# A change to a kernel

A Trainium2 kernel in Tile for eight cores. Each change is traced through the code before it is run; then its result is given, and at the end why.

## The inputs

From the reference program:

~~~python
D_MODEL = 1024
BATCH = 1
SEQ = 1024
DEPTH = 1
CHUNK = 64
Q_BLOCK = 128
EPS = 1e-6
MLSTM_HEADS = 4
MLSTM_HD = D_MODEL // MLSTM_HEADS
MLSTM_W = MLSTM_HEADS * MLSTM_HD
CONV_K = 4
DIFF_HEADS = 8
DIFF_HD = D_MODEL // (2 * DIFF_HEADS)
DIFF_W = DIFF_HEADS * 2 * DIFF_HD
RET_HEADS = 4
RET_HD = D_MODEL // RET_HEADS
RET_W = RET_HEADS * RET_HD
FFN_HIDDEN = -(-8 * D_MODEL // (3 * 256)) * 256
IN_SIZES = (MLSTM_W, MLSTM_W, MLSTM_W, MLSTM_W, MLSTM_HEADS, MLSTM_HEADS,
            DIFF_W, DIFF_W, DIFF_W,
            RET_W, RET_W, RET_W, RET_W,
            3 * D_MODEL)
N_IN = sum(IN_SIZES)
kernel_name = "hybrid_mlstm_diffattn_retention_block"
_drawn_inputs = setup_float32
def setup_float32(seed: int = 0) -> dict:
    key = jax.random.key(0)
    ks = jax.random.split(key, 16)
    f32 = jnp.float32
    def nrm(kk, shape, scale):
        return jax.random.normal(kk, shape, f32) * scale
    x = nrm(ks[0], (BATCH, SEQ, D_MODEL), 1.0)
    norm_gains = 1.0 + nrm(ks[1], (DEPTH, 4, D_MODEL), 0.05)
    w_in = nrm(ks[2], (DEPTH, D_MODEL, N_IN), D_MODEL ** -0.5)
    mlstm_conv = nrm(ks[3], (DEPTH, CONV_K, 2 * MLSTM_W), CONV_K ** -0.5)
    f_bias = jnp.broadcast_to(jnp.linspace(3.0, 6.0, MLSTM_HEADS, dtype=f32), (DEPTH, MLSTM_HEADS))
    i_bias = jnp.zeros((DEPTH, MLSTM_HEADS), f32)
    mlstm_gate_bias = jnp.stack([i_bias, f_bias], axis=1) + nrm(ks[4], (DEPTH, 2, MLSTM_HEADS), 0.1)
    diff_lambda = nrm(ks[5], (DEPTH, 4, DIFF_HD), 0.1)
    diff_subln = 1.0 + nrm(ks[6], (DEPTH, 2 * DIFF_HD), 0.05)
    w_mlstm_out = nrm(ks[7], (DEPTH, MLSTM_W, D_MODEL), MLSTM_W ** -0.5)
    w_diff_out = nrm(ks[8], (DEPTH, DIFF_W, D_MODEL), DIFF_W ** -0.5)
    w_ret_out = nrm(ks[9], (DEPTH, RET_W, D_MODEL), RET_W ** -0.5)
    w_out = nrm(ks[10], (DEPTH, D_MODEL, D_MODEL), D_MODEL ** -0.5)
    w_ffn_in = nrm(ks[11], (DEPTH, D_MODEL, 2 * FFN_HIDDEN), D_MODEL ** -0.5)
    w_ffn_out = nrm(ks[12], (DEPTH, FFN_HIDDEN, D_MODEL), FFN_HIDDEN ** -0.5)
    return {"x": x, "norm_gains": norm_gains, "w_in": w_in, "mlstm_conv": mlstm_conv,
            "mlstm_gate_bias": mlstm_gate_bias, "diff_lambda": diff_lambda,
            "diff_subln": diff_subln, "w_mlstm_out": w_mlstm_out, "w_diff_out": w_diff_out,
            "w_ret_out": w_ret_out, "w_out": w_out, "w_ffn_in": w_ffn_in,
            "w_ffn_out": w_ffn_out}
def setup_float32(seed=0):
    import zlib
    import numpy as np
    out = dict(_drawn_inputs(seed))
    spreads = {}
    factors = {}
    for name, (base, spread) in spreads.items():
        noise = np.random.default_rng([zlib.crc32(name.encode()), seed]).standard_normal(out[name].shape)
        drawn = base * np.exp(spread * noise) if base else spread * noise
        out[name] = __import__('jax').numpy.asarray(drawn.astype(out[name].dtype))
    for name, factor in factors.items():
        out[name] = (out[name] * factor).astype(out[name].dtype)
    return out
def setup_inputs():
    return {k: jnp.asarray(v).astype(jnp.bfloat16) for k, v in setup_float32(0).items()}
~~~

## The kernel

This version passes the check below.

~~~python
from contextlib import ExitStack
import ml_dtypes
import numpy as np
import concourse.bass as bass
from concourse import mybir
from concourse.kernels.custom_comms.mesh import tile_mesh_alltoall_device
from concourse.libnrt import PhysicalAddress
from concourse.replica_groups import get_dma_mask_from_physical, logical_to_physical_core_id
F32 = mybir.dt.float32
BF16 = mybir.dt.bfloat16
ALU = mybir.AluOpType
ACT = mybir.ActivationFunctionType
AX = mybir.AxisListType
D = 1024
S = 1024
P = 128
KB = D // P
NT = S // P
HID = 2816
EPS = 1e-6
GROUPS = [list(range(8))]
LAM_INIT = 0.2
NSC = 16
RT = 2.0 ** -6 / (256.0 * EPS) ** 0.5
def input_shard_spec():
    return {}
def _tables():
    sc = np.zeros((8, P, NSC), np.float32)
    for c in range(8):
        m = c < 4
        sc[c, :, 0] = 1.0 if m else 0.0
        sc[c, :, 1] = 0.0 if m else 1.0
        sc[c, :, 2] = 0.0 if m else 20.0
        sc[c, :, 3] = 0.0 if m else 8.0 * RT
        sc[c, :, 4] = 8.0 * RT if m else 0.0
        gam = 1.0 - 2.0 ** (-5.0 - (c - 4))
        sc[c, :, 5] = 0.0 if m else np.log(gam / (1.0 - gam))
        sc[c, :, 6] = 0.5 if m else 0.0
        sc[c, :, 7] = 0.0 if m else 0.5
        sc[c, :, 8] = -np.log(16.0)
        sc[c, :, 9] = 2.0 ** -6 if m else 0.0
        sc[c, :, 10] = np.log(2.0 ** -12)
    pos = np.arange(S)
    ka = np.zeros((8, 64, S), np.float32)
    qa = np.zeros((8, 64, S), np.float32)
    bd = np.zeros((8, 2, P, P), np.float32)
    q = np.arange(P)[:, None]
    k = np.arange(P)[None, :]
    for c in range(8):
        s = 2.0 ** -(c + 1)
        ka[c, 0] = s * (pos // P) * P
        ka[c, 1] = s * (pos % P)
        ka[c, 2] = 1.0
        ka[c, 3] = 1.0
        ka[c, 32] = 1.0
        qa[c, 0] = 1.0
        qa[c, 1] = 1.0
        qa[c, 2] = -s * (pos // P) * P
        qa[c, 3] = -s * (pos % P)
        cor = np.where(k > q, -2.0 * s * (k - q), 0.0)
        cor = np.where((k // 64) <= (q // 64), cor, -1e30)
        bd[c, 0] = cor
        bd[c, 1] = cor.T
    bf = ml_dtypes.bfloat16
    return sc, ka.astype(bf), qa.astype(bf), bd.astype(bf), np.eye(P).astype(bf)
def kernel(tc, ins, outs):
    nc = tc.nc
    with ExitStack() as es:
        _emit(tc, nc, ins, outs[0], es)
def _emit(tc, nc, ins, out, es):
    sc_np, ka_np, qa_np, bd_np, id_np = _tables()
    sc_d = nc.inline_tensor(sc_np)
    ka_d = nc.inline_tensor(ka_np)
    qa_d = nc.inline_tensor(qa_np)
    bd_d = nc.inline_tensor(bd_np)
    id_d = nc.inline_tensor(id_np)
    x = ins["x"][0]
    gains = ins["norm_gains"][0]
    w_in = ins["w_in"][0]
    conv = ins["mlstm_conv"][0]
    gbias = ins["mlstm_gate_bias"][0]
    dlam = ins["diff_lambda"][0]
    subln = ins["diff_subln"]
    w_outs = [ins["w_mlstm_out"][0], ins["w_diff_out"][0], ins["w_ret_out"][0]]
    w_out = ins["w_out"][0]
    w_f1 = ins["w_ffn_in"][0]
    w_f2 = ins["w_ffn_out"][0]
    pid = nc.partition_id()
    half = pid // 4
    head = pid % 4
    const = es.enter_context(tc.sbuf_pool(name="const", bufs=1))
    mem = es.enter_context(tc.sbuf_pool(name="mem", bufs=1))
    work = es.enter_context(tc.sbuf_pool(name="work", bufs=2))
    psum = es.enter_context(tc.psum_pool(name="psum", bufs=1))
    def at(kb, shape, dt, name):
        return mem.tile(shape, dt, name=name, offset=int(kb * 1024))
    turn = {"a": 0, "b": 0, "c": 0}
    def bank(kind, first, count, banks):
        n = turn[kind]
        turn[kind] += 1
        return psum.tile([P, 512 * banks], F32, name=f"ps{kind}{n}", offset=2048 * (first + n % count * banks))
    def big():
        return bank("a", 0, 2, 2)
    def single():
        return bank("c", 0, 4, 1)
    def small():
        return bank("b", 4, 4, 1)
    eng = mybir.EngineType
    es.enter_context(tc.manual_schedule(engines={eng.PE, eng.SP}))
    xts = []
    for t in range(NT):
        xt = at(131 + 2 * t, [P, D], BF16, f"x{t}")
        nc.sync.dma_start(out=xt[:], in_=x[t * P:(t + 1) * P, :])
        xts.append(xt)
    ident = const.tile([P, P], BF16, name="ident")
    nc.scalar.dma_start(out=ident[:], in_=id_d[:, :])
    gr = const.tile([32, P], BF16, name="gr")
    nc.scalar.dma_start(out=gr[:], in_=gains.rearrange("g (k p) -> (g k) p", p=P))
    def cols(dst, c0, n):
        nc.sync.dma_start(out=dst, in_=w_in[:, bass.ds(c0, n)].rearrange("(k p) n -> p k n", p=P))
    wdk = at(88.75, [P, KB, 2, P], BF16, "wdk")
    cols(wdk[:, :, 1, :], pid * 128 + 5128, 128)
    cols(wdk[:, :, 0, :], pid * 128 + 4104, 128)
    wqk = at(24, [P, KB, 2, 256], BF16, "wqk")
    lbase = pid * 256 + half * 6152
    cols(wqk[:, :, 1, :], lbase + 1024, 256)
    sc = const.tile([P, NSC], F32, name="sc")
    nc.sync.dma_start(out=sc[:], in_=sc_d[bass.ds(pid, 1), :, :].rearrange("o p n -> p (o n)"))
    cvr = const.tile([8, 256], BF16, name="cvr")
    nc.sync.dma_start(out=cvr[0:4, :], in_=conv[:, bass.ds(head * 256, 256)])
    nc.sync.dma_start(out=cvr[4:8, :], in_=conv[:, bass.ds(head * 256 + 1024, 256)])
    kaug = [at(92.75 + 2 * c, [P, S], BF16, f"kaug{c}") for c in range(2)]
    qaug = [at(96.75 + 2 * c, [P, S], BF16, f"qaug{c}") for c in range(2)]
    for c in range(2):
        lo = 64 if c == 0 else 0
        nc.sync.dma_start(out=kaug[c][lo:lo + 64, :], in_=ka_d[bass.ds(pid, 1), :, :].rearrange("o r s -> (o r) s"))
        nc.sync.dma_start(out=qaug[c][lo:lo + 64, :], in_=qa_d[bass.ds(pid, 1), :, :].rearrange("o r s -> (o r) s"))
    bd = const.tile([P, 2, P], BF16, name="bd")
    nc.sync.dma_start(out=bd[:], in_=bd_d[bass.ds(pid, 1), :, :, :].rearrange("o c p n -> p (o c) n"))
    cols(wqk[:, :, 0, :], lbase, 256)
    wvg = at(80.5, [P, KB, 516], BF16, "wvg")
    for i in range(3):
        cols(wvg[:, :, i * P:(i + 1) * P], pid * 128 + 11272 + 1024 * i, 128)
    cols(wvg[:, :, 384:512], pid * 128 + 6152, 128)
    wg = const.tile([P, KB, 8], BF16, name="wg")
    nc.sync.dma_start(out=wg[:], in_=w_in[:, 4096:4104].rearrange("(k p) n -> p k n", p=P))
    gbt = const.tile([P, 8], BF16, name="gbt")
    nc.sync.dma_start(out=gbt[:], in_=gbias.rearrange("a o -> (a o)").partition_broadcast(P))
    wvo = at(32, [P, KB, 2, 256], BF16, "wvo")
    cols(wvo[:, :, 0, :], lbase + 2048, 256)
    cols(wvo[:, :, 1, :], lbase + 3072, 256)
    lamt = const.tile([P, 4, 64], BF16, name="lamt")
    nc.sync.dma_start(out=lamt[:], in_=dlam.rearrange("a b -> (a b)").partition_broadcast(P))
    sub = const.tile([P, 1], BF16, name="sub")
    nc.sync.dma_start(out=sub[:], in_=subln.rearrange("o e -> e o"))
    slots = [0, 8, 16, 163, 24, 56, 64, 80.5, 32, 40, 48, 72, 155, 131, 139, 147]
    ring = []
    for b in (0, 2, 1):
        ring += [(w_outs[b], n * 512, 512) for n in range(2)]
    ring += [(w_out, n * 512, 512) for n in range(2)]
    for c0 in range(0, HID, 512):
        ring += [(w_f1, c0, min(512, HID - c0)), (w_f1, HID + c0, min(512, HID - c0))]
    nk2 = HID // P
    for k0 in range(0, nk2, 4):
        ring.append((None, k0, min(4, nk2 - k0)))
    wr = []
    def issue(upto):
        while len(wr) < min(upto, len(ring)):
            n = len(wr)
            w, c0, wd = ring[n]
            t = at(slots[n % len(slots)], [P, KB * 512], BF16, f"wr{n}")
            if w is None:
                v = t[:].rearrange("p (k n) -> p k n", n=1024)
                nc.sync.dma_start(out=v[:, 0:wd, :], in_=w_f2[c0 * P:(c0 + wd) * P, :].rearrange("(k p) n -> p k n", p=P))
            else:
                v = t[:].rearrange("p (k n) -> p k n", n=512)
                nc.sync.dma_start(out=v[:, :, 0:wd], in_=w[:, c0:c0 + wd].rearrange("(k p) n -> p k n", p=P))
            wr.append(v)
    used = [0]
    def done(n):
        used[0] += n
        if used[0] > 1:
            issue(len(slots) + used[0])
    issue(4)
    g1b = const.tile([P, D], BF16, name="g1b")
    nc.sync.dma_start(out=g1b[:], in_=gains[1, :].partition_broadcast(P))
    g3b = const.tile([P, D], BF16, name="g3b")
    nc.sync.dma_start(out=g3b[:], in_=gains[3, :].partition_broadcast(P))
    xo = const.tile([P, D], BF16, name="xo")
    nc.sync.dma_start(out=xo[:], in_=x[bass.ds(pid * P, P), :])
    mhalf = const.tile([P, 8], F32, name="mhalf")
    ones = const.tile([P, P], F32, name="ones")
    tri = const.tile([P, P], F32, name="tri")
    idf = const.tile([P, P], F32, name="idf")
    vd = at(100.75, [P, NT, 132], BF16, "vd")
    nm = at(102.875, [P, NT, P], BF16, "nm")
    gT = const.tile([P, 32], F32, name="gT")
    hT = at(40, [P, KB, S], BF16, "hT")
    ss = const.tile([P, NT], F32, name="ss")
    def rsqrt(dst, src, scale, eps_):
        n = src.shape[-1]
        nc.vector.tensor_scalar(dst, src, scale, eps_, ALU.mult, ALU.add)
        nc.gpsimd.tensor_tensor(dst, dst, mhalf[:, 0:n], ALU.pow)
    def sq(t, on_act):
        jk = at(56 + 2 * t, [P, D], BF16, f"junk{t}")
        if on_act:
            nc.scalar.activation(jk[:], xts[t][:], ACT.Square, accum_out=ss[:, t:t + 1])
        else:
            nc.vector.tensor_tensor_reduce(
                out=jk[:], in0=xts[t][:], in1=xts[t][:], scale=1.0, scalar=0.0,
                op0=ALU.mult, op1=ALU.add, accum_out=ss[:, t:t + 1])
    def scale_x(t, e):
        e.tensor_scalar(xts[t][:], xts[t][:], ss[:, t:t + 1], None, ALU.mult)
    def tr_x(g):
        for k in range(KB):
            ps = small()
            psb = ps[:].bitcast(BF16)
            for j in range(4):
                nc.tensor.transpose(psb[:, j * P:(j + 1) * P], xts[g * 4 + j][:, k * P:(k + 1) * P], ident[:])
            dst = hT[:, k, g * 512:(g + 1) * 512]
            if k % 2 == 1:
                nc.scalar.mul(dst, psb[:, 0:512], gT[:, k:k + 1])
            else:
                nc.vector.tensor_scalar(dst, psb[:, 0:512], gT[:, k:k + 1], None, ALU.mult)
    def proj_half(ps, w, n):
        for k in range(KB):
            nc.tensor.matmul(ps, w(k), hT[:, k, n * 512:(n + 1) * 512], start=(k == 0), stop=(k == KB - 1))
    def diff_qk(n, which):
        sl_ = slice(n * 512, (n + 1) * 512)
        ps = small()
        proj_half(ps[:], lambda k: wdk[:, k, which, :], n)
        if which == 1:
            nc.scalar.copy(kaug[0][0:64, sl_], ps[0:64, :])
            nc.vector.tensor_copy(kaug[1][64:128, sl_], ps[64:128, :])
        else:
            nc.scalar.mul(qaug[0][0:64, sl_], ps[0:64, :], 0.125)
            nc.vector.tensor_scalar(qaug[1][64:128, sl_], ps[64:128, :], 0.125, None, ALU.mult)
    def warm(n, w, r):
        ps = small()
        for _ in range(n):
            nc.tensor.matmul(ps[:, 0:512], w, r, start=True, stop=True)
    with tc.manual_schedule(engines={eng.Activation, eng.DVE, eng.Pool}):
        nc.gpsimd.memset(mhalf[:], -0.5)
        nc.gpsimd.memset(nm[:], 0.0)
        nc.gpsimd.memset(ones[:], 1.0)
        nc.gpsimd.memset(vd[:, :, 128:132], 1.0)
        nc.gpsimd.affine_select(out=tri[:], in_=ones[:], pattern=[[1, P]], compare_op=ALU.is_ge,
                                fill=0.0, base=0, channel_multiplier=-1)
        nc.gpsimd.tensor_copy(idf[:], ident[:])
        gps = small()
        gpsb = gps[:].bitcast(BF16)
        warm(5, nm[:, 0, :], nm[:, 0:4, :].rearrange("p a b -> p (a b)"))
        nc.tensor.transpose(gpsb[:, 0:32], gr[:], ident[0:32, 0:32])
        warm(14, nm[:, 0, :], nm[:, 0:4, :].rearrange("p a b -> p (a b)"))
        sq(0, True)
        sq(1, False)
        sq(2, True)
        sq(3, False)
        rsqrt(ss[:, 0:4], ss[:, 0:4], 1.0 / D, EPS)
        for t in range(4):
            scale_x(t, nc.vector)
        nc.vector.tensor_copy(gT[:], gpsb[:, 0:32])
        sq(4, True)
        sq(5, False)
        sq(6, True)
        sq(7, True)
        tr_x(0)
        rsqrt(ss[:, 4:8], ss[:, 4:8], 1.0 / D, EPS)
        for t in range(4, 8):
            scale_x(t, nc.vector)
        diff_qk(0, 1)
        diff_qk(0, 0)
        tr_x(1)
    gi = const.tile([P, NT, 2], F32, name="gi")
    bias = const.tile([P, 2], F32, name="bias")
    lf = const.tile([P, NT], F32, name="lf")
    lt = const.tile([P, NT], F32, name="lt")
    pre = const.tile([P, NT + 1], F32, name="pre")
    Fc = const.tile([P, NT], F32, name="Fc")
    uc = const.tile([P, NT], F32, name="uc")
    ub = const.tile([P, NT], F32, name="ub")
    mc = const.tile([P, NT], F32, name="mc")
    enm = const.tile([P, NT], F32, name="enm")
    c8 = const.tile([NT, P], F32, name="c8")
    pm = const.tile([P, NT + 1], F32, name="pm")
    tl = const.tile([P, NT], F32, name="tl")
    Mb = at(121, [P, S], F32, "Mb")
    one = ones[:, 0:1]
    nc.gpsimd.tensor_copy(wvg[:, :, 512:513], wg[:, :, bass.ds(head, 1)])
    nc.gpsimd.tensor_copy(wvg[:, :, 513:514], wg[:, :, bass.ds(head + 4, 1)])
    for i in range(2):
        nc.gpsimd.tensor_copy(bias[:, i:i + 1], gbt[:, bass.ds(head + 4 * i, 1)])
    nc.gpsimd.tensor_scalar(bias[:], bias[:], sc[:, 0:1], None, ALU.mult)
    nc.gpsimd.tensor_add(bias[:, 1:2], bias[:, 1:2], sc[:, 5:6])
    nc.gpsimd.memset(pre[:, 0:1], 0.0)
    nc.gpsimd.memset(pm[:, 0:1], 0.0)
    rows = {}
    def row_a():
        nc.vector.tensor_scalar(lf[:], gi[:, :, 1], sc[:, 0:1], bias[:, 1:2], ALU.mult, ALU.add)
        nc.scalar.activation(lt[:], lf[:], ACT.Abs)
        nc.scalar.activation(lt[:], lt[:], ACT.Exp, scale=-1.0)
        nc.scalar.activation(lt[:], lt[:], ACT.Ln, bias=1.0)
        nc.vector.scalar_tensor_tensor(out=lf[:], in0=lf[:], scalar=0.0, in1=lt[:], op0=ALU.min, op1=ALU.subtract)
        nc.vector.tensor_tensor_scan(out=pre[:, 1:NT + 1], data0=one.to_broadcast([P, NT]), data1=lf[:], initial=0.0,
                                     op0=ALU.mult, op1=ALU.add)
        nc.vector.tensor_scalar(uc[:], gi[:, :, 0], sc[:, 0:1], bias[:, 0:1], ALU.mult, ALU.add)
    def row_b():
        ps = small()
        nc.tensor.matmul(ps[:, 0:NT], tri[:], lf[:], start=True, stop=False)
        nc.tensor.matmul(ps[:, 0:NT], ones[:], pre[:, 0:NT], start=False, stop=True)
        nc.vector.tensor_sub(uc[:], uc[:], ps[:, 0:NT])
        nc.vector.tensor_copy(Fc[:], ps[:, 0:NT])
    def row_c():
        ps = small()
        nc.tensor.matmul(ps[0:NT, 0:P], uc[:], idf[:], start=True, stop=True)
        nc.vector.tensor_tensor_scan(out=c8[:], data0=one[0:NT].to_broadcast([NT, P]), data1=ps[0:NT, 0:P], initial=0.0,
                                     op0=ALU.mult, op1=ALU.max)
        nc.vector.tensor_scalar(ub[:], uc[:], -float(np.log(16.0)), None, ALU.add)
    def row_d():
        mb = [small(), small()]
        for j in range(NT):
            nc.tensor.matmul(mb[j // 4][:, j % 4 * P:(j % 4 + 1) * P], idf[0:NT, j:j + 1].to_broadcast([NT, P]), c8[:], start=True, stop=True)
        ps = small()
        nc.tensor.matmul(ps[:, 0:NT], c8[:], idf[0:NT, 0:NT], start=True, stop=True)
        mv = [m[:].rearrange("p (j n) -> p j n", n=P) for m in mb]
        for n in range(2):
            nc.vector.tensor_copy(tl[:, n * 4:n * 4 + 4], mv[n][:, :, P - 1])
        nc.vector.tensor_tensor_scan(out=pm[:, 1:NT + 1], data0=tl[:], data1=tl[:], initial=0.0, op0=ALU.max, op1=ALU.max)
        for n in range(2):
            nc.vector.tensor_tensor(Mb[:, n * 512:(n + 1) * 512].rearrange("p (j n) -> p j n", n=P), mv[n],
                                    pm[:, n * 4:n * 4 + 4].unsqueeze(2).to_broadcast([P, 4, P]), ALU.max)
        nc.vector.tensor_tensor(mc[:], ps[:, 0:NT], pm[:, 0:NT], ALU.max)
        nc.vector.tensor_add(mc[:], mc[:], Fc[:])
        nc.scalar.activation(enm[:], mc[:], ACT.Exp, scale=-2.0, bias=sc[:, 10:11])
    taps = const.tile([P, 2, 2, 4], F32, name="taps")
    cps = small()
    cpsb = cps[:].bitcast(BF16)
    for h in range(2):
        nc.tensor.transpose(cpsb[:, h * 8:(h + 1) * 8], cvr[:, h * P:(h + 1) * P], ident[0:8, 0:8])
    nc.vector.tensor_scalar(taps[:].rearrange("p a b c -> p (a b c)"), cpsb[:, 0:16], sc[:, 6:7], None, ALU.mult)
    nc.vector.tensor_scalar(taps[:, :, :, 3], taps[:, :, :, 3], sc[:, 7:8], None, ALU.add)
    lp = const.tile([P, 2, 64], F32, name="lp")
    nc.gpsimd.tensor_mul(lp[:], lamt[:, 0:4:2, :], lamt[:, 1:4:2, :])
    ls = const.tile([P, 2], F32, name="ls")
    nc.vector.reduce_sum(ls[:], lp[:], AX.X)
    nc.scalar.activation(ls[:], ls[:], ACT.Exp)
    nlam = const.tile([P, 1], F32, name="nlam")
    nc.vector.tensor_scalar(nlam[:], ls[:, 1:2], ls[:, 0:1], -LAM_INIT, ALU.subtract, ALU.add)
    sub8 = const.tile([P, 1], F32, name="sub8")
    nc.vector.tensor_scalar(sub8[:], sub[:], 1.0 - LAM_INIT, None, ALU.mult)
    lin = {}
    def lin_qk(b, h):
        raw = at(72 + 2.25 * h, [P, S + 4], BF16, f"raw{b}{h}")
        nc.gpsimd.memset(raw[:, 0:4], 0.0)
        acc = at(56 + 4 * h, [P, S], F32, f"acc{b}{h}")
        for n in range(2):
            ps = small()
            proj_half(ps[:], lambda k: wqk[:, k, b, h * P:(h + 1) * P], n)
            nc.scalar.copy(raw[:, 4 + n * 512:516 + n * 512], ps[:])
            nc.scalar.mul(acc[:, n * 512:(n + 1) * 512], ps[:], taps[:, h, b, 3:4])
        for j in range(3):
            nc.vector.scalar_tensor_tensor(out=acc[:], in0=raw[:, j + 1:j + 1 + S], scalar=taps[:, h, b, j:j + 1],
                                           in1=acc[:], op0=ALU.mult, op1=ALU.add)
        lin[b, h] = acc
    def lin_act(b, h):
        acc = lin[b, h]
        th = at(64 + 4 * h, [P, S], F32, f"th{b}{h}")
        nc.scalar.activation(th[:], acc[:], ACT.Tanh, scale=sc[:, 0:1], bias=sc[:, 2:3])
        dst = at(104.875 + 4 * b + 2 * h, [P, S], BF16, f"lin{b}{h}")
        nc.vector.scalar_tensor_tensor(out=dst[:], in0=th[:], scalar=1.0, in1=acc[:], op0=ALU.add, op1=ALU.mult)
        lin[b, h] = dst
    tgs = at(156, [P, NT, 384], BF16, "tgs")
    def vd_gates(t):
        pg, pv = small(), small()
        for k in range(KB):
            h = hT[:, k, t * P:(t + 1) * P]
            nc.tensor.matmul(pg[:, 0:384], h, wvg[:, k, 0:384], start=(k == 0), stop=(k == KB - 1))
            nc.tensor.matmul(pv[:, 0:130], h, wvg[:, k, 384:514], start=(k == 0), stop=(k == KB - 1))
        nc.vector.tensor_copy(vd[:, t, 0:P], pv[:, 0:128])
        nc.vector.tensor_copy(gi[:, t, :], pv[:, 128:130])
        nc.scalar.activation(tgs[:, t, :], pg[:, 0:384], ACT.Tanh, scale=0.5)
    vl = at(112.875, [P, NT, 260], BF16, "vl")
    nc.vector.tensor_copy(vl[:, :, 256:257], sc[:, 9:10].to_broadcast([P, NT, 1]))
    og = at(117, [P, NT, 256], BF16, "og")
    vops = {}
    def lin_vo_half(t, g):
        if g == 0:
            vops[t] = small()
        ps = vops[t]
        for k in range(g * 4, g * 4 + 4):
            nc.tensor.matmul(ps[:], hT[:, k, t * P:(t + 1) * P], wvo[:, k, :, :].rearrange("p a b -> p (a b)"),
                             start=(k == 0), stop=(k == KB - 1))
        if g == 0:
            return
        nc.scalar.copy(vl[:, t, 0:256], ps[:, 0:256])
        tz = at(76.5 + t % 2, [P, 256], F32, f"tz{t}")
        nc.scalar.activation(tz[:], ps[:, 256:512], ACT.Tanh, scale=0.5)
        zz = at(78.5 + t % 2, [P, 256], F32, f"zz{t}")
        nc.vector.tensor_scalar(zz[:], ps[:, 256:512], sc[:, 3:4], sc[:, 4:5], ALU.mult, ALU.add)
        nc.vector.scalar_tensor_tensor(out=og[:, t, :], in0=tz[:], scalar=1.0, in1=zz[:], op0=ALU.add, op1=ALU.mult)
    mrow = [96, 32]
    def row_max(i, c):
        ps = big()
        w = (i + 1) * P
        for n in range(0, w, 512):
            e = min(n + 512, w)
            last = e == w
            nc.tensor.matmul(ps[:, n:e], qaug[c][:, i * P:(i + 1) * P], kaug[c][:, n:e], start=True, stop=not last)
            if last:
                nc.tensor.matmul(ps[:, i * P:w], ident[:], bd[:, 0, :], start=False, stop=True)
        nc.vector.tensor_reduce(nm[:, i, mrow[c]:mrow[c] + 1], ps[:, 0:w], AX.X, ALU.max, negate=True)
    def max_rows(g):
        ps = small()
        for j in range(4):
            nc.tensor.matmul(ps[:, j * P:(j + 1) * P], nm[:, g * 4 + j, :], ident[:], start=True, stop=True)
        nc.vector.tensor_copy(qaug[0][96:97, g * 512:(g + 1) * 512], ps[96:97, :])
        nc.scalar.copy(qaug[1][32:33, g * 512:(g + 1) * 512], ps[32:33, :])
    def chunks(j):
        a = j * P
        r = []
        while a < S:
            e = min(S, (a // 512 + 1) * 512)
            r.append((a, e))
            a = e
        return r
    poff = [0.25 * sum(NT - i for i in range(j)) for j in range(NT)]
    pd = [[None] * NT, [None] * NT]
    pl = [None] * NT
    def diff_scores(j, c):
        ps = big()
        for a, e in chunks(j):
            first = a == j * P
            nc.tensor.matmul(ps[:, a:e], kaug[c][:, j * P:(j + 1) * P], qaug[c][:, a:e], start=True, stop=not first)
            if first:
                nc.tensor.matmul(ps[:, a:a + P], ident[:], bd[:, 1, :], start=False, stop=True)
        pd[c][j] = at(131 + 9 * c + poff[j], [P, S - j * P], BF16, f"pd{c}_{j}")
        nc.scalar.activation(pd[c][j][:], ps[:, j * P:S], ACT.Exp)
    def lin_scores(j):
        ps = big()
        for a, e in chunks(j):
            for h in range(2):
                nc.tensor.matmul(ps[:, a:e], lin[1, h][:, j * P:(j + 1) * P], lin[0, h][:, a:e], start=(h == 0), stop=(h == 1))
        wt = at(158 + 2 * (j % 2), [P, S], BF16, f"wt{j}")
        dg = work.tile([P, P], F32, name="dg")
        nc.vector.tensor_scalar(dg[:], Mb[:, j * P:(j + 1) * P], uc[:, j:j + 1], 0.0, ALU.subtract, ALU.max)
        nc.scalar.activation(dg[:], dg[:], ACT.Exp, scale=-1.0, bias=sc[:, 8:9])
        nc.gpsimd.affine_select(out=wt[:, j * P:(j + 1) * P], in_=dg[:], pattern=[[1, P]], compare_op=ALU.is_ge,
                                fill=0.0, base=0, channel_multiplier=-1)
        if j < NT - 1:
            nc.scalar.activation(wt[:, (j + 1) * P:S], Mb[:, (j + 1) * P:S], ACT.Exp, scale=-1.0, bias=ub[:, j:j + 1])
        pl[j] = at(149 + poff[j], [P, S - j * P], BF16, f"pl{j}")
        nc.vector.tensor_mul(pl[j][:], ps[:, j * P:S], wt[:, j * P:S])
    sd = at(125, [P, NT, P], BF16, "sd")
    oa = at(88.75, [P, NT, P], F32, "oa")
    so_d = const.tile([P, NT], F32, name="so_d")
    dparts = {}
    def diff_values(i):
        ps = single()
        for c in range(2):
            for j in range(i + 1):
                nc.tensor.matmul(ps[:, c * 256:c * 256 + 129], pd[c][j][:, (i - j) * P:(i - j + 1) * P], vd[:, j, 0:129],
                                 start=(j == 0), stop=(j == i))
        rr = work.tile([P, 2], F32, name=f"rr{i % 2}")
        nc.vector.reciprocal(rr[:], ps[:, 0:512].rearrange("p (c n) -> p c n", c=2)[:, :, 128])
        o1 = work.tile([P, P], F32, name=f"o1{i % 2}")
        nc.vector.tensor_scalar(rr[:, 1:2], rr[:, 1:2], nlam[:], None, ALU.mult)
        nc.scalar.mul(o1[:], ps[:, 256:384], rr[:, 1:2])
        dparts[i] = (ps, rr, o1)
    def diff_fin(i):
        ps, rr, o1 = dparts[i]
        nc.vector.scalar_tensor_tensor(out=oa[:, i, :], in0=ps[:, 0:128], scalar=rr[:, 0:1], in1=o1[:], op0=ALU.mult, op1=ALU.add)
        jk = work.tile([P, P], BF16, name="jk2")
        nc.scalar.activation(jk[:], oa[:, i, :], ACT.Square, accum_out=so_d[:, i:i + 1])
    hds = [None] * 4
    def diff_norm(g):
        s2 = slice(g * 2, g * 2 + 2)
        rsqrt(so_d[:, s2], so_d[:, s2], 1.0 / P, EPS)
    def diff_scale(g):
        hd = work.tile([P, 2, P], BF16, name=f"hd{g % 2}")
        for d in range(2):
            nc.scalar.mul(hd[:, d, :], oa[:, g * 2 + d, :], so_d[:, g * 2 + d:g * 2 + d + 1])
        hds[g] = hd
    def diff_transpose(g):
        tp = single()
        tpb = tp[:].bitcast(BF16)
        for j in range(2):
            nc.tensor.transpose(tpb[:, j * P:(j + 1) * P], hds[g][:, j, :], ident[:])
        nc.vector.tensor_scalar(sd[:, g * 2:g * 2 + 2, :].rearrange("p a b -> p (a b)"), tpb[:, 0:256], sub8[:], None, ALU.mult)
    sl = at(127, [P, NT, 256], BF16, "sl")
    hms = [None] * NT
    parts = {}
    def lin_values(i):
        ps = small()
        for j in range(i + 1):
            nc.tensor.matmul(ps[:, 0:257], pl[j][:, (i - j) * P:(i - j + 1) * P], vl[:, j, 0:257],
                             start=(j == 0), stop=(j == i))
        dn = work.tile([P, 1], F32, name="dn")
        nc.vector.tensor_scalar(dn[:], ps[:, 256:257], ps[:, 256:257], enm[:, i:i + 1], ALU.mult, ALU.max)
        jk = work.tile([P, 256], BF16, name="jk3")
        so = work.tile([P, 1], F32, name=f"so2{i % 2}")
        nc.scalar.activation(jk[:], ps[:, 0:256], ACT.Square, scale=RT, accum_out=so[:])
        nc.gpsimd.tensor_add(so[:], so[:], dn[:])
        nc.gpsimd.tensor_tensor(so[:], so[:], mhalf[:, 0:1], ALU.pow)
        parts[i] = (ps, so)
    def lin_fin(i):
        ps, so = parts[i]
        hm = const.tile([P, 256], BF16, name=f"hm{i % 4}")
        nc.vector.scalar_tensor_tensor(out=hm[:], in0=ps[:, 0:256], scalar=so[:], in1=og[:, i, :], op0=ALU.mult, op1=ALU.mult)
        hms[i] = hm
    def lin_transpose(i):
        tp = single()
        tpb = tp[:].bitcast(BF16)
        for d in range(2):
            for h in range(2):
                o = (d * 2 + h) * P
                nc.tensor.transpose(tpb[:, o:o + P], hms[i + d][:, h * P:(h + 1) * P], ident[:])
        nc.scalar.copy(sl[:, i:i + 2, :].rearrange("p a b -> p (a b)"), tpb[:, 0:512])
    rd = const.tile([P, 8, P], BF16, name="rd")
    rl = const.tile([P, 8, 256], BF16, name="rl")
    tgr = const.tile([P, 8, 384], BF16, name="tgr")
    gate = const.tile([1, 8], BF16, name="gate")
    if True:
        diff_qk(1, 1)
        diff_qk(1, 0)
        lin_qk(1, 0)
        vd_gates(0)
        lin_act(1, 0)
        row_max(0, 0)
        vd_gates(1)
        row_max(0, 1)
        lin_qk(1, 1)
        row_max(1, 0)
        vd_gates(2)
        lin_act(1, 1)
        row_max(1, 1)
        vd_gates(3)
        row_max(2, 0)
        row_max(2, 1)
        lin_qk(0, 0)
        row_max(3, 0)
        vd_gates(4)
        lin_act(0, 0)
        row_max(3, 1)
        vd_gates(5)
        row_max(4, 0)
        lin_qk(0, 1)
        issue(5)
        max_rows(0)
        row_max(4, 1)
        vd_gates(6)
        lin_act(0, 1)
        row_max(5, 0)
        vd_gates(7)
        row_a()
        tile_mesh_alltoall_device(tc, tgr[:], tgs[:], replica_groups=GROUPS)
        issue(8)
        row_max(5, 1)
        lin_vo_half(0, 0)
        row_max(6, 0)
        lin_vo_half(0, 1)
        row_max(6, 1)
        lin_vo_half(1, 0)
        row_max(7, 0)
        lin_vo_half(1, 1)
        row_max(7, 1)
        row_b()
        lin_vo_half(2, 0)
        max_rows(1)
        lin_vo_half(2, 1)
        row_c()
        lin_vo_half(3, 0)
        diff_scores(0, 0)
        row_d()
        lin_vo_half(3, 1)
        diff_scores(0, 1)
        for t in range(4, 8):
            lin_scores(2 * (t - 4))
            lin_vo_half(t, 0)
            diff_scores(t - 3, 0)
            diff_scores(t - 3, 1)
            lin_vo_half(t, 1)
            lin_scores(2 * (t - 4) + 1)
        issue(12)
        hs = ExitStack()
        heads = hs.enter_context(tc.collective(replica_groups=GROUPS, shared_outs=[rl[:], rd[:]], sems=2))
        A2A = "R P S F -> S P R F"
        hs.enter_context(tc.manual_schedule(engines={eng.Activation, eng.DVE, eng.Pool}))
        lin_values(0)
        diff_scores(5, 0)
        diff_scores(5, 1)
        lin_values(1)
        diff_scores(6, 0)
        diff_scores(6, 1)
        lin_values(2)
        lin_fin(0)
        diff_scores(7, 0)
        diff_scores(7, 1)
        lin_values(3)
        lin_fin(1)
        diff_values(0)
        lin_values(4)
        lin_fin(2)
        lin_transpose(0)
        diff_fin(0)
        lin_values(5)
        lin_fin(3)
        diff_values(1)
        lin_values(6)
        lin_fin(4)
        diff_fin(1)
        lin_transpose(2)
        lin_values(7)
        lin_fin(5)
        diff_values(2)
        lin_transpose(4)
        lin_fin(6)
        diff_fin(2)
        diff_values(3)
        lin_fin(7)
        lin_transpose(6)
        heads.remote_dma_broadcast_einops(rl[:], sl[:], remote_sem=heads.sems[0], rearrange=A2A)
        diff_norm(0)
        diff_values(4)
        diff_fin(3)
        diff_norm(1)
        diff_scale(0)
        diff_fin(4)
        diff_values(5)
        diff_transpose(0)
        diff_scale(1)
        diff_fin(5)
        diff_norm(2)
        diff_values(6)
        diff_transpose(1)
        diff_fin(6)
        diff_values(7)
        diff_scale(2)
        diff_fin(7)
        diff_transpose(2)
        diff_norm(3)
        heads.wait_inc(heads.sems[0], 16, acquire=[rl[:]])
        nc.sync.dma_start(out=gate[:], in_=rl[0:1, 0, 0:8])
        issue(13)
        diff_scale(3)
        yb = at(92.75, [P, 3, D], BF16, "yb")
        yT = at(98.75, [P, KB, P], BF16, "yT")
        def branch(b, lhs, w0, between=None):
            for n in range(2):
                w = wr[w0 + n]
                ps = small()
                for k in range(KB):
                    if between and (n, k) == (1, 3):
                        between()
                    nc.tensor.matmul(ps[:], lhs(k), w[:, k, :], start=(k == 0), stop=(k == KB - 1))
                done(1)
                nc.vector.scalar_tensor_tensor(
                    out=yb[:, b, n * 512:(n + 1) * 512].rearrange("p (c n) -> p c n", n=P),
                    in0=tgr[:, n * 4:n * 4 + 4, b * P:(b + 1) * P], scalar=1.0,
                    in1=ps[:].rearrange("p (c n) -> p c n", n=P), op0=ALU.add, op1=ALU.mult)
        def diff_end():
            diff_transpose(3)
            heads.remote_dma_broadcast_einops(rd[:], sd[:], remote_sem=heads.sems[1], rearrange=A2A)
            heads.wait_inc(heads.sems[1], 16, acquire=[rd[:]])
            nc.sync.dma_start(out=gate[:], in_=rd[0:1, 0, 0:8])
        branch(0, lambda k: rl[:, k // 2, (k % 2) * P:(k % 2 + 1) * P], 0, diff_end)
        hs.close()
        branch(2, lambda k: rl[:, 4 + k // 2, (k % 2) * P:(k % 2 + 1) * P], 2)
        branch(1, lambda k: rd[:, k, :], 4)
        for n in range(2):
            ps = small()
            for kk in range(4):
                k = n * 4 + kk
                for m, b in enumerate((0, 2, 1)):
                    nc.tensor.matmul(ps[:, kk * P:(kk + 1) * P], yb[:, b, k * P:(k + 1) * P], ident[:], start=(m == 0), stop=(m == 2))
            f = nc.scalar.mul if n == 0 else nc.vector.tensor_scalar_mul
            f(yT[:, n * 4:(n + 1) * 4, :].rearrange("p a b -> p (a b)"), ps[:], 0.5)
        njk = [0]
        def sumsq(dst, src, eng):
            njk[0] += 1
            jk = at(100.75 + njk[0] % 4, [P, 512], BF16, f"jks{njk[0]}")[:, 0:src.shape[-1]]
            if eng == 0:
                nc.scalar.activation(jk, src, ACT.Square, accum_out=dst)
            else:
                nc.vector.tensor_tensor_reduce(out=jk, in0=src, in1=src, scale=1.0, scalar=0.0, op0=ALU.mult, op1=ALU.add, accum_out=dst)
        def rstd(parts, name):
            r = work.tile([P, 1], F32, name=name)
            nc.vector.tensor_scalar(r[:], parts[:, 0:1], 1.0 / D, EPS, ALU.mult, ALU.add)
            for i in range(1, parts.shape[-1]):
                nc.vector.tensor_scalar(r[:], parts[:, i:i + 1], 1.0 / D, r[:], ALU.mult, ALU.add)
            nc.gpsimd.tensor_tensor(r[:], r[:], mhalf[:, 0:1], ALU.pow)
            return r
        x1 = at(104.875, [P, D], F32, "x1o")
        h2T = at(110.875, [P, KB, P], BF16, "h2To")
        yg = at(118.5, [P, D], BF16, "ygo")
        dr = at(120.5, [P, P], BF16, "dr")
        s1 = work.tile([P, 2], F32, name="s1")
        s2 = work.tile([P, 2], F32, name="s2")
        yps = []
        for n in range(2):
            w = wr[6 + n]
            ps = small()
            yps.append(ps)
            for k in range(KB):
                nc.tensor.matmul(ps[:], yT[:, k, :], w[:, k, :], start=(k == 0), stop=(k == KB - 1))
            done(1)
            sumsq(s1[:, n:n + 1], ps[:], 0)
            nc.vector.tensor_mul(yg[:, n * 512:(n + 1) * 512], ps[:], g1b[:, n * 512:(n + 1) * 512])
        r1 = rstd(s1, "r1")
        nc.vector.tensor_scalar(dr[:], ident[:], r1[:], None, ALU.mult)
        xps = [small(), small()]
        for k in range(KB):
            nc.tensor.matmul(xps[k // 4][:, k % 4 * P:(k % 4 + 1) * P], xo[:, k * P:(k + 1) * P], ident[:], start=(k % 4 == 0), stop=False,
                             skip_group_check=True)
        warm(5, ident[:], g1b[:, 0:512])
        for n in range(2):
            for kk in range(4):
                k = n * 4 + kk
                nc.tensor.matmul(xps[n][:, kk * P:(kk + 1) * P], yg[:, k * P:(k + 1) * P], dr[:], start=False, stop=(kk == 3),
                                 skip_group_check=True)
            psb = xps[n]
            for kk in range(4):
                k = n * 4 + kk
                if kk % 2 == 0:
                    nc.scalar.mul(h2T[:, k, :], psb[:, kk * P:(kk + 1) * P], gT[:, 16 + k:17 + k])
                else:
                    nc.vector.tensor_scalar(h2T[:, k, :], psb[:, kk * P:(kk + 1) * P], gT[:, 16 + k:17 + k], None, ALU.mult)
        for n in range(2):
            c = slice(n * 512, (n + 1) * 512)
            nc.vector.scalar_tensor_tensor(out=x1[:, c], in0=yg[:, c], scalar=r1[:], in1=xo[:, c], op0=ALU.mult, op1=ALU.add)
            sumsq(s2[:, n:n + 1], x1[:, c], 0)
        r2 = rstd(s2, "r2")
        r2h = work.tile([P, 1], F32, name="r2h")
        nc.vector.tensor_scalar(r2h[:], r2[:], 0.5, None, ALU.mult)
        r2q = work.tile([P, 1], F32, name="r2q")
        nc.vector.tensor_mul(r2q[:], r2h[:], r2[:])
        fT = at(112.875, [P, nk2, P], BF16, "fTo")
        pend = []
        def ffn_transpose():
            f, k0, nb = pend.pop(0)
            tp = small()
            tpb = tp[:].bitcast(BF16)
            for j in range(nb):
                nc.tensor.transpose(tpb[:, j * P:(j + 1) * P], f[:, j * P:(j + 1) * P], ident[:])
            nc.scalar.copy(fT[:, k0:k0 + nb, :].rearrange("p a b -> p (a b)"), tpb[:, 0:nb * P])
        c0 = 0
        while c0 < HID:
            n = min(512, HID - c0)
            ib_ = c0 // 512
            wa, wu = wr[8 + 2 * ib_], wr[9 + 2 * ib_]
            ps = big()
            if c0 == 0:
                warm(3, ident[:], g1b[:, 0:512])
            for k in range(KB):
                nc.tensor.matmul(ps[:, 0:n], h2T[:, k, :], wa[:, k, 0:n], start=(k == 0), stop=(k == KB - 1))
            for k in range(KB):
                if k == 4 and pend:
                    ffn_transpose()
                nc.tensor.matmul(ps[:, 512:512 + n], h2T[:, k, :], wu[:, k, 0:n], start=(k == 0), stop=(k == KB - 1))
            done(2)
            th = at(124.5 + 2 * (ib_ % 2), [P, 512], F32, f"fth{ib_}")
            nc.scalar.activation(th[:, 0:n], ps[:, 0:n], ACT.Tanh, scale=r2h[:])
            nc.vector.scalar_tensor_tensor(out=th[:, 0:n], in0=th[:, 0:n], scalar=1.0, in1=ps[:, 0:n], op0=ALU.add, op1=ALU.mult)
            f = at(128.5 + ib_ % 2, [P, 512], BF16, f"ff{ib_}")
            nc.vector.scalar_tensor_tensor(out=f[:, 0:n], in0=th[:, 0:n], scalar=r2q[:], in1=ps[:, 512:512 + n], op0=ALU.mult, op1=ALU.mult)
            pend.append((f, c0 // P, n // P))
            c0 += n
        w2 = wr[20:26]
        res = at(122.5, [P, D], BF16, "reso")
        s3 = work.tile([P, 3], F32, name="s3")
        fg = at(92.75, [P, D], F32, "fgo")
        cuts = [(0, 512), (512, 768), (768, 1024)]
        ffps = [small() for _ in cuts]
        def f2(n, k0, k1):
            a, e = cuts[n]
            for k in range(k0, k1):
                nc.tensor.matmul(ffps[n][:, 0:e - a], fT[:, k, :], w2[k // 4][:, k % 4, a:e], start=(k == 0), stop=(k == nk2 - 1))
        f2(0, 0, 8)
        if len(pend) > 1:
            ffn_transpose()
        f2(0, 8, 20)
        f2(1, 0, 8)
        ffn_transpose()
        f2(1, 8, 16)
        f2(0, 20, nk2)
        f2(1, 16, nk2)
        f2(2, 0, nk2)
        def scaled(n):
            a, e = cuts[n]
            nc.vector.tensor_mul(fg[:, a:e], ffps[n][:, 0:e - a], g3b[:, a:e])
        for n, (a, e) in enumerate(cuts):
            sumsq(s3[:, n:n + 1], ffps[n][:, 0:e - a], 0)
            if n < 2:
                scaled(n)
        r3 = rstd(s3, "r3")
        scaled(2)
        for n in range(2):
            c = slice(n * 512, (n + 1) * 512)
            nc.vector.scalar_tensor_tensor(out=res[:, c], in0=fg[:, c], scalar=r3[:], in1=x1[:, c], op0=ALU.mult, op1=ALU.add)
    halves = [slice(n * 512, (n + 1) * 512) for n in range(2)]
    every = [[at(2 * r + n, [P, 512], BF16, f"every{r}{n}") for n in range(2)] for r in range(7)]
    order = (1, 2, 4, 5, 6, 3, 7)
    with tc.collective(replica_groups=GROUPS, shared_outs=[e[:] for ee in every for e in ee], sems=14) as cc:
        for arm in tc.SwitchCoreId([eng.Pool]):
            rank = arm.logical % 8
            first = arm.logical - rank
            core = [logical_to_physical_core_id(first + r, arm.node_id_4, trn_type="TRN2") for r in range(8)]
            assert core[rank] == arm.pa.phys, (core, rank, arm.pa.phys)
            mask = [get_dma_mask_from_physical(core[r], core[0]) for r in range(8)]
            if rank == 0:
                cc.wait_entry_barrier(synchronizes=[e[:] for ee in every for e in ee])
                for n in range(2):
                    for r in order:
                        cc.wait_inc(cc.sems[2 * r - 2 + n], mask[r].bit_count(), acquire=[every[r - 1][n][:]])
            else:
                to = PhysicalAddress.from_phys(core[0], node_id=arm.node_id_4)
                for n in range(2):
                    cc.remote_dma(every[rank - 1][n][:], res[:, halves[n]], remote_sem=cc.sems[2 * rank - 2 + n], pid=to.pnc,
                                  routing_id=to.rid, dma_engine_mask=mask[rank])
    with tc.If(pid == 0):
        for n in range(2):
            nc.sync.dma_start(out=out[0, 0:P, halves[n]], in_=res[:, halves[n]])
            for i, r in enumerate(order):
                e = nc.scalar if i % 2 == 0 else nc.sync
                e.dma_start(out=out[0, r * P:(r + 1) * P, halves[n]], in_=every[r - 1][n][:])
~~~

## The check

Each version is built for the chip and then run in the instruction-level simulator with its race detector on. The run must end, and the outputs must be finite and agree with the reference within bounds. A version can fail by a data race, a semaphore race, a deadlock, NaN or inf, wrong values, a read of memory that it has not written, or a refusal by the build. The simulator fills memory that was never written with NaN and refuses most reads of bytes that still belong to an earlier tile. Tile gives a tile its slot at its first write; tiles of one tag take their slots in the order in which the code first writes them, while other ready work may be reordered; a deadlock over slots is found when the kernel is built. The race detector takes semaphore waits and drains, with what follows from them, as order. Queue order serves between TensorE's matmuls and transposes, except in the row-tile case below; on another engine it does not order a compute instruction's write after an earlier compute instruction's read, whatever the distance. It also counts as data races, when nothing orders them, two engines on one PSUM bank and 32-partition quadrant, reads included; two matmuls from different row tiles of one tiling mode into one bank and quadrant; and two Pool instructions in which different Q7 cores both read or both write the same 16 partitions, the cores being counted from each operand's start partition. A wait on an engine's compute instruction covers its earlier compute instructions. Most reads of SBUF or PSUM bytes last written under another tensor's name are refused, padding included.

## Change 1, to the kernel above

~~~diff
--- before.py
+++ after.py
@@ -574,14 +574,18 @@
         lin_vo_half(3, 1)
         diff_scores(0, 1)
         for t in range(4, 8):
-            lin_scores(2 * (t - 4))
             lin_vo_half(t, 0)
             diff_scores(t - 3, 0)
             diff_scores(t - 3, 1)
+            if t > 4:
+                lin_scores(2 * (t - 5))
             lin_vo_half(t, 1)
-            lin_scores(2 * (t - 4) + 1)
+            if t > 4:
+                lin_scores(2 * (t - 5) + 1)
         issue(12)
         hs = ExitStack()
+        lin_scores(6)
+        lin_scores(7)
         heads = hs.enter_context(tc.collective(replica_groups=GROUPS, shared_outs=[rl[:], rd[:]], sems=2))
         A2A = "R P S F -> S P R F"
         hs.enter_context(tc.manual_schedule(engines={eng.Activation, eng.DVE, eng.Pool}))
@@ -617,26 +621,25 @@
         diff_fin(2)
         diff_values(3)
         lin_fin(7)
+        diff_values(4)
         lin_transpose(6)
         heads.remote_dma_broadcast_einops(rl[:], sl[:], remote_sem=heads.sems[0], rearrange=A2A)
         diff_norm(0)
-        diff_values(4)
         diff_fin(3)
         diff_norm(1)
         diff_scale(0)
         diff_fin(4)
         diff_values(5)
-        diff_transpose(0)
         diff_scale(1)
         diff_fin(5)
         diff_norm(2)
         diff_values(6)
-        diff_transpose(1)
+        diff_transpose(0)
         diff_fin(6)
         diff_values(7)
+        diff_transpose(1)
         diff_scale(2)
         diff_fin(7)
-        diff_transpose(2)
         diff_norm(3)
         heads.wait_inc(heads.sems[0], 16, acquire=[rl[:]])
         nc.sync.dma_start(out=gate[:], in_=rl[0:1, 0, 0:8])
@@ -649,16 +652,18 @@
                 w = wr[w0 + n]
                 ps = small()
                 for k in range(KB):
-                    if between and (n, k) == (1, 3):
-                        between()
+                    if between and k == 3:
+                        between(n)
                     nc.tensor.matmul(ps[:], lhs(k), w[:, k, :], start=(k == 0), stop=(k == KB - 1))
                 done(1)
                 nc.vector.scalar_tensor_tensor(
                     out=yb[:, b, n * 512:(n + 1) * 512].rearrange("p (c n) -> p c n", n=P),
                     in0=tgr[:, n * 4:n * 4 + 4, b * P:(b + 1) * P], scalar=1.0,
                     in1=ps[:].rearrange("p (c n) -> p c n", n=P), op0=ALU.add, op1=ALU.mult)
-        def diff_end():
-            diff_transpose(3)
+        def diff_end(n):
+            diff_transpose(2 + n)
+            if n == 0:
+                return
             heads.remote_dma_broadcast_einops(rd[:], sd[:], remote_sem=heads.sems[1], rearrange=A2A)
             heads.wait_inc(heads.sems[1], 16, acquire=[rd[:]])
             nc.sync.dma_start(out=gate[:], in_=rd[0:1, 0, 0:8])
@@ -696,6 +701,8 @@
         s1 = work.tile([P, 2], F32, name="s1")
         s2 = work.tile([P, 2], F32, name="s2")
         yps = []
+        order = es.enter_context(ExitStack())
+        order.enter_context(tc.manual_schedule(engines={eng.Activation, eng.DVE, eng.Pool}))
         for n in range(2):
             w = wr[6 + n]
             ps = small()
@@ -704,26 +711,25 @@
                 nc.tensor.matmul(ps[:], yT[:, k, :], w[:, k, :], start=(k == 0), stop=(k == KB - 1))
             done(1)
             sumsq(s1[:, n:n + 1], ps[:], 0)
-            nc.vector.tensor_mul(yg[:, n * 512:(n + 1) * 512], ps[:], g1b[:, n * 512:(n + 1) * 512])
+            if n == 0:
+                nc.vector.tensor_mul(yg[:, 0:512], ps[:], g1b[:, 0:512])
         r1 = rstd(s1, "r1")
+        nc.vector.tensor_mul(yg[:, 512:1024], yps[1][:], g1b[:, 512:1024])
         nc.vector.tensor_scalar(dr[:], ident[:], r1[:], None, ALU.mult)
         xps = [small(), small()]
         for k in range(KB):
             nc.tensor.matmul(xps[k // 4][:, k % 4 * P:(k % 4 + 1) * P], xo[:, k * P:(k + 1) * P], ident[:], start=(k % 4 == 0), stop=False,
                              skip_group_check=True)
-        warm(5, ident[:], g1b[:, 0:512])
+        warm(3, ident[:], g1b[:, 0:512])
         for n in range(2):
             for kk in range(4):
                 k = n * 4 + kk
                 nc.tensor.matmul(xps[n][:, kk * P:(kk + 1) * P], yg[:, k * P:(k + 1) * P], dr[:], start=False, stop=(kk == 3),
                                  skip_group_check=True)
-            psb = xps[n]
-            for kk in range(4):
-                k = n * 4 + kk
-                if kk % 2 == 0:
-                    nc.scalar.mul(h2T[:, k, :], psb[:, kk * P:(kk + 1) * P], gT[:, 16 + k:17 + k])
-                else:
-                    nc.vector.tensor_scalar(h2T[:, k, :], psb[:, kk * P:(kk + 1) * P], gT[:, 16 + k:17 + k], None, ALU.mult)
+        nc.vector.tensor_mul(h2T[:, 0:4, :], xps[0][:].rearrange("p (k n) -> p k n", n=P),
+                             gT[:, 16:20].unsqueeze(2).to_broadcast([P, 4, P]))
+        for kk in range(4):
+            nc.scalar.mul(h2T[:, 4 + kk, :], xps[1][:, kk * P:(kk + 1) * P], gT[:, 20 + kk:21 + kk])
         for n in range(2):
             c = slice(n * 512, (n + 1) * 512)
             nc.vector.scalar_tensor_tensor(out=x1[:, c], in0=yg[:, c], scalar=r1[:], in1=xo[:, c], op0=ALU.mult, op1=ALU.add)
@@ -733,11 +739,12 @@
         nc.vector.tensor_scalar(r2h[:], r2[:], 0.5, None, ALU.mult)
         r2q = work.tile([P, 1], F32, name="r2q")
         nc.vector.tensor_mul(r2q[:], r2h[:], r2[:])
+        order.close()
         fT = at(112.875, [P, nk2, P], BF16, "fTo")
         pend = []
-        def ffn_transpose():
+        def ffn_transpose(bank=small):
             f, k0, nb = pend.pop(0)
-            tp = small()
+            tp = bank()
             tpb = tp[:].bitcast(BF16)
             for j in range(nb):
                 nc.tensor.transpose(tpb[:, j * P:(j + 1) * P], f[:, j * P:(j + 1) * P], ident[:])
@@ -753,7 +760,7 @@
             for k in range(KB):
                 nc.tensor.matmul(ps[:, 0:n], h2T[:, k, :], wa[:, k, 0:n], start=(k == 0), stop=(k == KB - 1))
             for k in range(KB):
-                if k == 4 and pend:
+                if k == 4 and pend and c0 + 512 < HID:
                     ffn_transpose()
                 nc.tensor.matmul(ps[:, 512:512 + n], h2T[:, k, :], wu[:, k, 0:n], start=(k == 0), stop=(k == KB - 1))
             done(2)
@@ -775,11 +782,11 @@
             for k in range(k0, k1):
                 nc.tensor.matmul(ffps[n][:, 0:e - a], fT[:, k, :], w2[k // 4][:, k % 4, a:e], start=(k == 0), stop=(k == nk2 - 1))
         f2(0, 0, 8)
-        if len(pend) > 1:
-            ffn_transpose()
-        f2(0, 8, 20)
+        ffn_transpose(single)
+        f2(0, 8, 16)
         f2(1, 0, 8)
-        ffn_transpose()
+        f2(0, 16, 20)
+        ffn_transpose(single)
         f2(1, 8, 16)
         f2(0, 20, nk2)
         f2(1, 16, nk2)
~~~

### Trace

1. The hunks in order.
 a. `lin_scores(0..5)` move one trip later in the `t` loop, and 6 and 7 move after `issue(12)` (big banks 0-3, `wt`, `dg`, `pl`).
 b. `diff_values(4)` moves ahead of `lin_transpose(6)`, and `diff_transpose(0)`, `(1)` and `(2)` move later (single banks 0-3, `rr`, `o1`, `hd`, `sd`).
 c. `between` now runs at k == 3 of both halves, and `diff_end(n)` does transposes 2 and 3.
 d. An ExitStack `order` opens manual scheduling of Activation, DVE and Pool from `s1`/`s2` to `r2q`.
 e. The second half of `yg` is written after `rstd(s1)`, `warm` goes from 5 to 3, and `h2T` is written by one DVE multiply plus four ACT muls.
 f. `ffn_transpose` takes a bank function; the last two transposes now both run behind the loop, on `single`, and the f2 pieces are reordered.

2. Hunk a, coverage. t=4 runs no `lin_scores`; t=5 runs 0 and 1; t=6 runs 2 and 3; t=7 runs 4 and 5; then 6 and 7 follow. All eight `pl[j]` exist before `lin_values(0)`, which is emitted after the collective opens.

3. Hunk a, memory. Does `issue(12)` now overwrite something `lin_scores(6)` reads? Ring entries 8 to 11 take slots 32, 40, 48 and 72, that is `wvo`, `hT` and the `raw`/`tz`/`zz` area. `lin_scores` reads `lin` (104.875 to 112.875), `Mb` (121 to 125), `uc`, `ub` and `sc`, and writes `wt` (158 to 162), `dg` and `pl` (149 to 158). None overlap. Entry 12 (slot 155) overlaps `pl` and `wt`, but `issue(13)` stays after `lin_values(7)`. `wt` still overlaps `tgs`, the all-to-all source; a later first write keeps the same tracked dependence.

4. Hunk a, PSUM. Each `big()` tile is fully read inside its own call, so no big tile is read after the second next one is written. Between `lin_vo_half(t, 0)` and `(t, 1)` no `small()` is taken, so `vops[t]` survives.

5. Hunk b, single rotation, four banks. values0 c0 b0; lin_tr0 c1 b1; values1 c2 b2; lin_tr2 c3 b3; values2 c4 b0; lin_tr4 c5 b1; values3 c6 b2; values4 c7 b3; lin_tr6 c8 b0; values5 c9 b1; values6 c10 b2; diff_tr0 c11 b3; values7 c12 b0; diff_tr1 c13 b1; diff_tr2 c14 b2; diff_tr3 c15 b3. Is any tile retaken before its `diff_fin`? b0 at c8 follows fin(2); b2 at c10 follows fin(3); b3 at c11 follows fin(4); b1 at c13 follows fin(5); b2 at c14 follows fin(6). Each `diff_fin` is emitted before the retake, so every late read still meets its own data.

6. Hunk b, work slots. `diff_values(4)` still precedes `diff_fin(3)`. The tags are `rr{i % 2}` and `o1{i % 2}` with bufs 2: `rr0` is used by 0, 2 and 4, so 4 needs the slot of 0, freed at `diff_fin(0)`, well earlier on the in-order DVE. `rr1` of 3 is another tag. `hd0` serves g = 0 and 2 in two slots. There is no slot cycle.

7. Hunk b, norms. `diff_norm(1)` reads `so_d` columns 2 and 3 after fin(3); `diff_norm(2)` reads 4 and 5 after fin(5); `diff_scale(2)` follows that; `diff_norm(3)` follows fin(7). `diff_transpose(0)` and `(1)` come after scales 0 and 1. Each value has its writer first.

8. Hunk c. At n=0, k=3 `between(0)` runs `diff_transpose(2)` and returns; at n=1, k=3 it runs `diff_transpose(3)`, then the `rd` send, wait and gate. So `sd` is complete before the send, and the send happens once. The transposes go to banks 2 and 3 while the branch group is open in banks 4-7; by the Trainium skill's PSUM page a `first_mm` clears bits only in its own bank and quadrants, so the open sum is safe.
 Could two cores wait on each other? The `rd` send now has two transposes behind the `rl` wait instead of one, but each core's `rl` send precedes its `rl` wait and needs nothing from a peer's `rd`. No cycle forms.

9. Hunk d. `order` is closed after `r2q`; later `order = (1, 2, 4, 5, 6, 3, 7)` rebinds the name, and the emptied stack left in `es` closes with nothing to do. `hs.close()` precedes it, so nesting holds. In-order Activation, DVE and Pool here follow code order, and every operand is written earlier in that order: `s1`, then `r1` through Pool pow, then `dr`. PE and SP also go in code order, so no cycle is possible.

10. Hunk e, small banks. Take `yps[0]` at bank b: `yps[1]` is b+1, `xps` are b+2 and b+3, and `warm(3)` takes b again. Does the delayed read of `yps[1]` come after its bank is retaken? `nc.vector.tensor_mul(yg[:, 512:1024], yps[1][:], ...)` is emitted before `warm`, and `warm` takes the bank of `yps[0]`, whose reads are earlier. Bank b+1 is next taken by `warm` in the FFN at c0 = 0. Both are behind their reads.

11. Hunk e, operands. The multiply has one PSUM input, `xps[0]` as [P, 4, P], and `gT[:, 16:20].unsqueeze(2).to_broadcast([P, 4, P])` from SBUF, which is legal since VectorE may take at most one PSUM tensor, by the Trainium skill's PSUM page. The output `h2T[:, 0:4, :]` has the same shape. Gain row g=2, block k is column 16 + k: 16..19, then 20 + kk for blocks 4..7. Before, `gT[:, 16 + k]` gave the same values. Both groups are stopped before the reads, and the two engines read different banks.
 `warm` writes scratch only, so its count does not touch results.

12. Hunk f, transposes. Six blocks: c0 = 0, 512, ..., 2560. Trips 1, 2, 3 and 4 pop f0 to f3; for trip 5, 2560 + 512 < 2816 is false, so `pend` leaves with f4 and f5. f4 sits at 128.5 and f5 at 129.5; f3, also at 129.5, is read in trip 4 before f5 is written. f2(0, 0, 8) and f2(0, 8, 16) use fT 0..15, all written by trips 1 to 4. f4 fills 16..19 before f2(0, 16, 20), f5 fills 20 and 21 before f2(0, 20, nk2) and f2(1, 16, nk2). All k appear once: n=0 is 0-8, 8-16, 16-20, 20-22, and n=1 is 0-8, 8-16, 16-22. start at 0 and stop at 21 still bracket each group.

13. Hunk f, banks. Two transposes on `small` beside three `ffps` tiles would have retaken an open one; `single` avoids that. Its turns are 16 and 17, so banks 0 and 1. Big turns before the FFN number 16 + 16 + 8 = 40, so blocks 4 and 5 are 44 (banks 0-1) and 45 (banks 2-3). Bank 0-1 belongs to block 4, whose last reader produced f4, which the transpose needs anyway. Block 5's banks, possibly still being read, are not touched.

14. Weighing. No step left a fault open. The riskiest new access is the deferred read of `yps[1]`, closed by the bank count in step 10, with the single rotation of step 5 next, closed by each `diff_fin` preceding its bank's retake. The arithmetic is unchanged. A pass is expected.

Verdict before the run: it passes the check (chance of passing: 90 in 100).

### Result

The version passed the check.

## Why change 1 passed

A near version deadlocked:

~~~text
concourse.bass_interp.DeadlockException: Deadlock detected!
Tile psb93_1923 (needed by I-1924, InstMatmult from kernel.py::750) is waiting for a slot of tag 'offset=10240 bytes=2048 bufs=1 align_bytes=32' of pool 'psum' (bufs=1); all of that tag's slots are held by psb89_1886.
If the tiles on a line above must be live at the same time, raise bufs= for their tag or give some of them another tag.
If tiles on the same bytes must be live at the same time, give one of them other bytes, for example with offset= or a larger ring window.
Core 0, ins I-1925, InstMatmult from kernel.py::750 deadlocked waiting for instruction I-1924, InstMatmult from kernel.py::750 to start in instruction I-1925
[cut]
~~~

From that version to this one:

~~~diff
--- before.py
+++ after.py
@@ -743,7 +743,7 @@
         fT = at(112.875, [P, nk2, P], BF16, "fTo")
         pend = []
-        def ffn_transpose():
+        def ffn_transpose(bank=small):
             f, k0, nb = pend.pop(0)
-            tp = small()
+            tp = bank()
             tpb = tp[:].bitcast(BF16)
             for j in range(nb):
@@ -783,10 +783,9 @@
                 nc.tensor.matmul(ffps[n][:, 0:e - a], fT[:, k, :], w2[k // 4][:, k % 4, a:e], start=(k == 0), stop=(k == nk2 - 1))
         f2(0, 0, 8)
-        if len(pend) > 1:
-            ffn_transpose()
+        ffn_transpose(single)
         f2(0, 8, 16)
         f2(1, 0, 8)
         f2(0, 16, 20)
-        ffn_transpose()
+        ffn_transpose(single)
         f2(1, 8, 16)
         f2(0, 20, nk2)
~~~

The place most exposed is the FFN tail. `ffps = [small() for _ in cuts]` assigns three of the four `small` banks to the `f2` sums, and `if k == 4 and pend and c0 + 512 < HID` now leaves two transposes, f4 and f5, to run among the `f2` pieces. `ffn_transpose(single)` keeps it right: both go to banks 0 and 1 instead.

The near version called `small()` for both. Counting `small()` turns, `ffps` are psb89, psb90 and psb91, f4 takes psb92, and f5 takes psb93, which shares offset 10240 (bank 5) with psb89. The message says exactly that: a transpose needs psb93, whose slot psb89 holds. But psb89 is still to be written by `f2(0, 20, nk2)`, which follows that transpose on the PE queue, kept in code order, and reads what it produces. Neither can go first. The deciding rule, one slot per offset held until the tile's last use, comes from the message and the code.

The kernel before the change popped f4 inside the last trip, so only f5 remained and took the fourth `small` bank.

On `single`, turns 16 and 17 fall in the banks of `big()` turn 44, block 4, whose reads end in producing f4.

The trace in hindsight. Step 13 decided it: it saw that two `small` transposes beside three `ffps` tiles retake an open one, and counted turns 16, 17, 44 and 45; all recount correctly. Step 9's "so no cycle is possible" rests on operand order alone, which the near version shows is not enough, since slots can close a cycle on queues in code order; step 10's bank count supplies what is missing for the `small` banks of that region. Step 14 ranked the `yps[1]` read as riskiest, though the near run points to step 13's place. The pass settles the doubts on the single rotation, the moved `lin_scores` and the two `diff_end` calls for the simulator; a chip was not run.

To carry over. When transposes move from inside a loop to between pieces of open accumulations, count the bank turns by hand and check that no new tile retakes the bank of a sum that a later instruction on the same in-order queue must still finish.
